# A change to a kernel

A Trainium2 kernel in raw Bass. Each change is traced through the code before it is run; then its result is given, and at the end why.

## The inputs

From the reference program:

~~~python
D_MODEL = 1024
BATCH = 1
SEQ = 256
DEPTH = 2
GRID_W = 64
CTX_LEN = 256
EPS = 1e-6
N_BRANCH = 4
BRANCH_W = 512
POOL_GROUPS = 4
POOL_GC = BRANCH_W // POOL_GROUPS
POOL_WINDOWS = (2, 4, 8, 16)
DIFF_HEADS = 4
DIFF_DH = 64
DIFF_DV = BRANCH_W // DIFF_HEADS
DIFF_QBLOCK = 128
ROPE_BASE = 10000.0
SGU_GROUPS = 4
SGU_GC = BRANCH_W // SGU_GROUPS
SGU_CHUNK = 128
NA_HEADS = 8
NA_DH = BRANCH_W // NA_HEADS
NA_WIN_R = 8
NA_WIN_C = 16
N_EXPERTS = 16
EC_CAPACITY = 2
D_EXPERT = 1024
COL_SIZES = (
    DIFF_HEADS * 2 * DIFF_DH,
    BRANCH_W,
    BRANCH_W,
    BRANCH_W,
    DIFF_HEADS * 2 * DIFF_DH,
    BRANCH_W,
    BRANCH_W,
    BRANCH_W,
    BRANCH_W,
    N_BRANCH * D_MODEL,
)
KV_COLS = sum(COL_SIZES[:4])
IN_COLS = sum(COL_SIZES)
kernel_name = "hybrid_gated_branch_dit_block"
_drawn_inputs = setup_inputs
def setup_inputs(seed: int = 0) -> dict:
    key = jax.random.key(seed)
    ks = jax.random.split(key, 24)
    nrm = lambda k, shape, s: jax.random.normal(k, shape, jnp.float32) * s
    D, L, E, F = D_MODEL, DEPTH, N_EXPERTS, D_EXPERT
    return {
        'x': nrm(ks[0], (BATCH, SEQ, D), 1.0),
        'c': nrm(ks[1], (BATCH, D), 1.0),
        'ctx': nrm(ks[2], (BATCH, CTX_LEN, D), 1.0),
        'c_ctx': nrm(ks[3], (D,), 1.0),
        'w_mod': nrm(ks[4], (L, D, 6 * D), 0.5 * D ** -0.5),
        'b_mod': nrm(ks[5], (L, 6 * D), 0.02),
        'norm1_g': 1.0 + nrm(ks[6], (L, D), 0.02),
        'norm2_g': 1.0 + nrm(ks[7], (L, D), 0.02),
        'w_in': nrm(ks[8], (L, D, IN_COLS), D ** -0.5),
        'pool_w': nrm(ks[9], (L, POOL_GROUPS, POOL_GC, POOL_GC), POOL_GC ** -0.5),
        'pool_scale': 1.0 + nrm(ks[10], (L, BRANCH_W), 0.1),
        'diff_lambda': nrm(ks[11], (L, 4, DIFF_DH), 0.1),
        'diff_subln_g': 1.0 + nrm(ks[12], (L, DIFF_DV), 0.02),
        'sgu_norm_g': 1.0 + nrm(ks[13], (L, BRANCH_W), 0.02),
        'sgu_w': nrm(ks[14], (L, SGU_GROUPS, SGU_CHUNK, SGU_CHUNK), SGU_CHUNK ** -0.5),
        'sgu_b': 1.0 + nrm(ks[15], (L, SGU_GROUPS, SGU_CHUNK), 0.1),
        'na_rpb': nrm(ks[16], (L, NA_HEADS, 2 * NA_WIN_R - 1, 2 * NA_WIN_C - 1), 0.1),
        'w_br': nrm(ks[17], (L, N_BRANCH, BRANCH_W, D), BRANCH_W ** -0.5),
        'w_out': nrm(ks[18], (L, D, D), D ** -0.5),
        'router_w': nrm(ks[19], (L, D, E), D ** -0.5),
        'moe_w1': nrm(ks[20], (L, E, D, F), D ** -0.5),
        'moe_w3': nrm(ks[21], (L, E, D, F), D ** -0.5),
        'moe_w2': nrm(ks[22], (L, E, F, D), F ** -0.5),
        'final_g': 1.0 + nrm(ks[23], (D,), 0.02),
    }
def setup_inputs(seed=0):
    import zlib
    import numpy as np
    out = dict(_drawn_inputs(seed))
    spreads = {}
    factors = {'norm1_g': 5.33,
     'norm2_g': 5.848,
     'diff_lambda': 3.451,
     'diff_subln_g': 8.0,
     'sgu_norm_g': 8.0,
     'sgu_b': 3.22,
     'na_rpb': 8.0,
     'final_g': 2.908}
    for name, (base, spread) in spreads.items():
        noise = np.random.default_rng([zlib.crc32(name.encode()), seed]).standard_normal(out[name].shape)
        drawn = base * np.exp(spread * noise) if base else spread * noise
        out[name] = __import__('jax').numpy.asarray(drawn.astype(out[name].dtype))
    for name, factor in factors.items():
        out[name] = (out[name] * factor).astype(out[name].dtype)
    return out
~~~

## The kernel

This version passes the check below. Parts that the changes do not touch are left out, as marked.

~~~python
import math
from contextlib import ExitStack
import numpy as np
import concourse.bass as bass
from concourse import mybir
D = 1024
T = 256
L = 2
GRID_W = 64
NBR = 4
E = 16
CAP = 2 * T // E
# ... lines 13 to 16 left out
KD = D // 128
# ... lines 18 to 24 left out
GROUPS = [("su", "f", 3584), ("sv", "t", 4096), ("pz", "f", 3072), ("dk", "f", 0), ("dv", "t", 512),
# ... lines 26 to 31 left out
NC_ALL = NW + NBR * KD + KD
MERGE_ORDER = (0, 2, 1, 3)
C_ID, C_SELC = 0, 128
# ... lines 35 to 77 left out
        self.sem, self.per_layer = sem, per_layer
    def at(self, layer, count):
        return self.sem, sum(self.per_layer[:layer]) + count
def streams(l):
    return 2 if l < L - 1 else 1
def by_engine(units):
    n = {"act": 0, "dve": 0}
    for u in units:
# ... lines 86 to 88 left out
    return units, n
def w_units(l):
    units, later, nw, na, nt = [], [], 0, 0, 0
    for i, (name, kind, col) in enumerate(GROUPS):
        wide = name in KV or streams(l) == 2
        tiles = 4 if wide else 2
        for ch in range(4):
            q = 4 * i + ch
            if kind == "f":
                units.append(dict(kind="w", name=name, ch=ch, q=q, tokens=2 * T if wide else T, bank=nw % 4,
                                  by="act" if name == "su" or q % 2 else "dve"))
                nw += 1
            else:
                units.append(dict(kind="part", name=name, ch=ch, q=q, banks=[(nw + m) % 4 for m in range(tiles)]))
                if ch == 3:
                    for m in range(tiles):
                        nt += m < tiles - 1
                        units.append(dict(kind="tile", name=name, m=m, q=q, bank=(nw + m) % 4, last=m == tiles - 1,
                                          sums=nt, by="act" if name == "sv" or m % 2 else "dve"))
                    nw += tiles
            for u in later:
                units.append(dict(u, bank=4 + na % 4))
# ... lines 111 to 118 left out
    units += [dict(u, bank=4 + (na + n) % 4) for n, u in enumerate(later)]
    return by_engine(units)
def splits_here(u):
    return u["kind"] == "w" or (u["kind"] == "part" and u["ch"] < 3) or (u["kind"] == "tile" and u["last"])
# ... lines 123 to 127 left out
def tr_units(l):
    blocks = attention_blocks(l)
    nb = len(blocks)
    units = []
    for i in range(attention_slots(l)):
        if i >= 7 and (i - 7) % 4 == 0 and (i - 7) // 4 < nb // 8:
            units.append(dict(kind="o", g=(i - 7) // 4, by="act", slot=i))
        if 0 <= i - 1 < nb:
            units.append(dict(kind="p", b=i - 1, a=0, by="act", slot=i))
            if blocks[i - 1][0] == "na":
                units.append(dict(kind="p", b=i - 1, a=1, by="dve", slot=i))
    for t, u in enumerate(units):
        u["t"] = t
    return by_engine(units)
# ... lines 142 to 173 left out
def build(nc, A, out):
# ... lines 175 to 180 left out
    with ctx:
# ... lines 182 to 216 left out
        with ExitStack() as mixers:
            wr = sb("wr", [128, 2, 2, 1024], f32r, mixers)
            hTr = sb("hTr", [128, 2, KD, 2 * T], f32r, mixers)
# ... lines 220 to 222 left out
        PS = ctx.enter_context(nc.psum_tensor("PS", [128, 8, 512], f32))
# ... lines 224 to 265 left out
        ident = cst[:, C_ID:C_ID + 128]
# ... lines 267 to 281 left out
        at = work[:, 4:6, :]
# ... lines 283 to 294 left out
        consts_loaded = counter("consts_loaded")
# ... lines 296 to 308 left out
        scale_cols = counter("scale_cols")
# ... lines 310 to 320 left out
        NN = [2 * n for _, _, n in norms]
        sq_done = signal("sq_done", *NN)
        mean_done = signal("mean_done", norms[0][2], 0, norms[2][2], 0, 2)
        rstd_done = signal("rstd_done", *[n for _, _, n in norms[:4]], 2)
# ... lines 325 to 329 left out
        h_lo = signal("h_lo", 8, 8)
        w_hi = signal("w_hi", NC_ALL, NC_ALL)
        w_lo = signal("w_lo", NC_ALL, NC_ALL)
        chunk_sum = signal("chunk_sum", NC_ALL - 2, NC_ALL - 2)
        rw_scaled = signal("rw_scaled", 1, 1)
        WU = [w_units(l) for l in range(L)]
        aux_sum = signal("aux_sum", *[sum(u["kind"] in AUX for u in us) for us, _ in WU])
        tile_sum = signal("tile_sum", *[max(u.get("sums", 0) for u in us) for us, _ in WU])
        w_act = signal("w_act", *[n["act"] for _, n in WU])
        w_dve = signal("w_dve", *[n["dve"] for _, n in WU])
        dve_step = counter("dve_step")
# ... lines 341 to 355 left out
        tr_made = signal("tr_made", *[len(u) for u, _ in TU])
        at_act = signal("at_act", *[n["act"] for _, n in TU])
        at_dve = signal("at_dve", *[n["dve"] for _, n in TU])
# ... lines 359 to 464 left out
        for l in range(L):
            for q in range(NW + 2):
                item("chunk", l, q, w_lo.at(l, q + 1))
            done = MOD0 if l == 0 else 0
            for u in MERGE[l]:
                for m_, k in u["mod"][:-1]:
                    mod_item(l, done + m_, k)
                item("chunk", l, NW + u["n"] + 2, w_lo.at(l, NW + u["n"] + 3))
# ... lines 473 to 476 left out
            for k in range(2, KD):
                item("chunk", l, NW + NM + k, w_lo.at(l, NW + NM + k + 1))
# ... lines 479 to 489 left out
        def tr_banks(l):
            return [(s, kp) for s in range(2) for kp in range(4)]
        def mod_pairs(l):
            order = tr_banks(l)
            if l:
                return [(s, kp, n) for n, (s, kp) in enumerate(order)]
            return [(s, kp, order.index((s, kp))) for kp in range(4) for s in range(2)]
# ... lines 497 to 512 left out
        def last_of(units, name, kind):
            n = {"act": 0, "dve": 0}
            for u in units:
# ... lines 516 to 519 left out
        def _(sync):
# ... lines 521 to 524 left out
            def load_items(lo, hi):
                for n in range(lo, hi):
                    kind, l, idx, _ = items[n]
# ... lines 528 to 533 left out
                    elif kind == "br":
                        src = A["w_br"][l, idx]
                        dst = dst[:, 0:512]
                    elif idx < NW + NM:
# ... lines 538 to 571 left out
            for n, (kind, l, idx, _) in enumerate(items):
# ... lines 573 to 576 left out
            sync.dma_start(stay[:, :], A["stay"]).then_inc(consts_loaded, 16)
            sync.dma_start(cst[:, 0:C_FIRST], A["cst"][:, 0:C_FIRST]).then_inc(consts_loaded, 16)
# ... lines 579 to 583 left out
            sync.dma_start(cst[:, C_FIRST:], A["cst"][:, C_FIRST:]).then_inc(consts_loaded, 16)
            sync.dma_start(bm[:, :, :], A["gate_bias"][0]).then_inc(gate_bias_loaded[0], 16)
            for l in range(L):
# ... lines 587 to 594 left out
                def load_slot(i, n, first):
                    _, s, turn = e_place(l, n, first)
# ... lines 597 to 601 left out
                def load_extra(n):
# ... lines 603 to 606 left out
                    elif e == 1:
# ... lines 608 to 612 left out
                def load_last():
                    for g0 in range(0, G, 2):
                        for hh in range(2):
                            for g in (g0, g0 + 1):
                                n = 5 * G + g
                                _, s, turn = e_place(l, n, False)
# ... lines 619 to 635 left out
                for n in range(ESLOT + EXTRA[l], 6 * G):
                    load_slot(0, n, True)
                with sync.Fori(1, NP[l] - 1) as i:
                    for n in range(6 * G):
                        load_slot(i, n, False)
                for n in range(5 * G):
                    load_slot(NP[l] - 1, n, False)
                load_last()
                sync.wait_ge(extra_used, sum(EXTRA[:l + 1]))
            sync.wait_ge(e_freed[3], freed_before(L, 3))
            sync.dma_start(fin_gain, A["final_g"]).then_inc(consts_loaded, 16)
            out_v = out.rearrange("o (m p) d -> p (o m) d", p=128)
            for m in range(2):
                sync.wait_ge(fin_act, m + 1)
                sync.wait_ge(fin_dve, m + 1)
                sync.dma_start(out_v[:, m, :], fin_out[:, m * D:(m + 1) * D]).then_inc(out_stored, 16)
            sync.wait_ge(out_stored, 32)
        @block.tensor
        def _(pe):
            def mm(o, a, b, first, last):
                return nc.tensor.matmul(o, a, b, start=first, stop=last)
            def take(key):
                slot, use = item_at[key]
                pe.wait_ge(loaded[slot], 16 * (use + 1))
                return ring[:, slot, :]
            def three(o, wh, wl, ah, al, first, last, weights_move):
                if weights_move:
                    mm(o, ah, wh, first, False)
                    mm(o, ah, wl, False, False)
                    return mm(o, al, wh, False, last)
                mm(o, wh, ah, first, False)
                mm(o, wh, al, False, False)
                return mm(o, wl, ah, False, last)
            def mod_post(l, n):
                part = mod_of(l, n)[1]
                if part % 3 == 2:
                    return
                pe.wait_ge(*mod_part.at(l, n + 1))
                col = 256 + 32 * (part // 3) + 16 * (part % 3)
                turned = PS[:, 7, col:col + 16].rearrange("p (j c s) -> p c j s", j=PQ, c=2)
                for c in range(2):
                    half_row = modp[:, n % 2, c::2] if part > 2 else modp[:, n % 2, c * 128:(c + 1) * 128]
                    i = mm(turned[:, c, :, :], half_row, cst[:, C_SELC:C_SELC + 8], True, True)
                if l == 0 and n == 0:
                    i.then_inc(scale_cols, 1)
                elif part % 3 == 1 or (l == 0 and n < MOD0):
                    i.then_inc(mod_cols.sem, 1)
            def mod_chunk(l, n, k):
                if ("mod", l, KD * n + k) in item_at:
                    w = take(("mod", l, KD * n + k))
                else:
                    pe.wait_ge(late_loaded[k - NSLOT], 16 * (l + 1))
                    w = late_w[:, k - NSLOT, :]
                if k == 0:
                    if n:
                        pe.wait_ge(*mod_part.at(l, n))
                    if l == 0 and n == MOD0:
                        pe.wait_ge(*mod_ready.at(0, 1))
                    if n == (MOD0 if l == 0 else 0) + len(mod_steps(l)[0]):
                        pe.wait_ge(*mod_ready.at(l, 3 if l == 0 else 1))
                o = PS[:, mod_bank(l, n), 0:MQ]
                by_fours = w.rearrange("q (a p b c) -> q a b p c", a=2, b=2, c=2)
                for j in range(PQ):
                    if mod_of(l, n)[1] in (3, 4):
                        dst = o[32 * j:32 * j + 32, :].rearrange("q (p c) -> q p c", c=2)
                        src = by_fours[:, j // 2, j % 2, :, :]
                    else:
                        dst, src = o[32 * j:32 * j + 32, :], w[:, j * MQ:(j + 1) * MQ]
                    i = nc.tensor.matmul(dst, cond[:, k, :], src,
                                         start=(k == 0), stop=(k == KD - 1),
                                         tile_position=(0, 32 * j), skip_group_check=True)
                i.then_inc(mod_step.sem, 1)
            def transposes(l, banks):
                for s, kp in banks:
                    pe.wait_ge(*xn_ready.at(2 * l, 1 + max(tile_order(2 * l).index(2 * s + j) for j in range(2))))
                    for kk in range(2):
                        for j in range(2):
                            k = 2 * kp + kk
                            i = nc.tensor.transpose(PS[:, 4 * s + kp, kk * T + j * 128:kk * T + (j + 1) * 128],
                                                    xn[:, at_tile(2 * s + j), k * 128:(k + 1) * 128], ident)
# ... lines 716 to 741 stand in the diff
                        continue
                    if l and u["kind"] == "part" and u["q"] == 6:
                        transposes(l, tr_banks(l)[4:])
                    if u["kind"] == "part":
                        q = u["q"]
                        pe.wait_ge(*w_lo.at(l, q + 1))
                        for m, bank in enumerate(u["banks"]):
                            if u["ch"] == 0:
                                free(bank)
                            for kk in range(2):
                                k = 2 * u["ch"] + kk
                                i = three(PS[:, bank, :], wr[:, q % 2, 0, kk * 512:(kk + 1) * 512],
                                          wr[:, q % 2, 1, kk * 512:(kk + 1) * 512], hTr[:, 0, k, m * 128:(m + 1) * 128],
                                          hTr[:, 1, k, m * 128:(m + 1) * 128], k == 0, k == KD - 1, True)
                            if m == len(u["banks"]) - 1:
                                i.then_inc(chunk_sum.sem, 1)
                            elif u["ch"] == 3:
                                i.then_inc(tile_sum.sem, 1)
                        continue
# ... lines 761 to 772 stand in the diff
                                      wr[:, q % 2, 1, k * 128:(k + 1) * 128], hTr[:, 0, k, 0:u["tokens"]],
# ... lines 774 to 779 stand in the diff
                        for c in range(2):
                            i = mm(bank[:, c * T:(c + 1) * T], cst[:, C_PERM:C_PERM + 128],
                                   region[u["name"]][:, 2 * u["pair"] + c, 0:T], True, True)
                        i.then_inc(aux_sum.sem, 1)
                    elif u["kind"] == "pool":
                        g = u["g"]
                        pe.wait_ge(*pooled.at(l, g + 1))
                        mm(bank[:, 0:tok], par[:, P_POOLW + g * 128:P_POOLW + (g + 1) * 128],
                           region["pz"][:, g, 0:tok], True, True).then_inc(aux_sum.sem, 1)
                    else:
                        g = u["g"]
                        pe.wait_ge(par_loaded[l], 16)
                        pe.wait_ge(*v_norm.at(l, 2 * NS))
                        for m in range(2 * NS):
                            i = mm(bank[:, m * 128:(m + 1) * 128], region["sv"][:, m, g * 128:(g + 1) * 128],
                                   par[:, P_SGUW + g * 128:P_SGUW + (g + 1) * 128], True, True)
                        i.then_inc(aux_sum.sem, 1)
                for bank in range(4, 8):
                    free(bank)
                blocks, nb = BL[l], NB[l]
                tr, tr_n = TU[l]
                def score(b):
                    kind, s, qt, h = blocks[b]
                    q, k = (region["dq"], region["dk"]) if kind == "diff" else (region["nq"], region["nk"])
                    k0, nk = (0, 2 * T) if s == 0 else (T, T)
                    if b >= 1:
                        pe.wait_ge(*exps.at(l, b))
                    for a in range(2):
                        i = mm(PS[:, a, 0:nk], q[64 * a:64 * a + 64, h, s * T + qt * 128:s * T + (qt + 1) * 128],
                               k[64 * a:64 * a + 64, h, k0:k0 + nk], True, True)
                    i.then_inc(scores.sem, 1)
                def emptied(t):
                    if t >= 2:
                        o = tr[t - 2]
                        pe.wait_ge(*own(o, at_act, at_dve).at(l, o["nth"]))
                def turn(u):
                    b = u["b"]
                    nkt = 4 if blocks[b][1] == 0 else 2
                    pe.wait_ge(*probs.at(l, b + 1))
                    emptied(u["t"])
                    for kt in range(nkt):
                        i = nc.tensor.transpose(PS[:, 2 + u["t"] % 2, kt * 128:(kt + 1) * 128],
                                                p_t[:, b % 2, u["a"], kt * 128:(kt + 1) * 128], ident)
                    i.then_inc(tr_made.sem, 1)
                def values(b):
                    kind, s, qt, h = blocks[b]
                    nkt, m0 = (4, 0) if s == 0 else (2, 2)
                    g = b // 4
                    if b % 4 == 0 and g >= 1:
                        pe.wait_ge(*o_norm.at(l, g))
                    mine = [u for u in tr if u["kind"] == "p" and u["b"] == b]
                    for u in mine:
                        pe.wait_ge(*own(u, at_act, at_dve).at(l, u["nth"]))
                    c = slice(h * 128, (h + 1) * 128)
                    for kt in range(nkt):
                        keys = slice(kt * 128, (kt + 1) * 128)
                        if kind == "diff":
                            i = mm(PS[:, 4, c], at[:, mine[0]["t"] % 2, keys], region["dv"][:, m0 + kt, c],
                                   kt == 0, kt == nkt - 1)
                            continue
                        for u in mine:
                            f = h * 128 + u["a"] * 64
                            i = nc.tensor.matmul(PS[64 * u["a"]:64 * u["a"] + 64, 4, c], region["nv"][:, m0 + kt, f:f + 64],
                                                 at[:, u["t"] % 2, keys], start=(kt == 0), stop=(kt == nkt - 1),
                                                 tile_position=(0, 64 * u["a"]))
                    i.then_inc(pv.sem, 1)
                def turn_out(u):
                    pe.wait_ge(*o_norm.at(l, u["g"] + 1))
                    emptied(u["t"])
                    for c in range(4):
                        i = nc.tensor.transpose(PS[:, 2 + u["t"] % 2, c * 128:(c + 1) * 128],
                                                on[:, c * 128:(c + 1) * 128], ident)
                    i.then_inc(tr_made.sem, 1)
                def attention(slot):
                    if slot == 0:
                        pe.wait_ge(*w_act.at(l, counts["act"]))
                        pe.wait_ge(*w_dve.at(l, counts["dve"]))
                    for u in tr:
                        if u["slot"] == slot and u["kind"] == "o":
                            turn_out(u)
# ... lines 860 to 867 left out
                for u in MERGE[l]:
                    n, j, v = u["n"], NW + u["n"], u["v"]
                    for what, arg in unit_events(u):
                        if what == "gates":
                            if arg == 0:
                                pe.wait_ge(*w_lo.at(l, j + 1))
                                if n:
                                    pe.wait_ge(*sigs.at(l, n))
                            for k in range(arg * KD // 2, (arg + 1) * KD // 2):
                                i = three(PS[:, 5, 0:tok], wr[:, j % 2, 0, k * 128:(k + 1) * 128],
                                          wr[:, j % 2, 1, k * 128:(k + 1) * 128], hTr[:, 0, k, 0:tok],
                                          hTr[:, 1, k, 0:tok], k == 0, k == KD - 1, False)
                            if arg == 1:
                                i.then_inc(chunk_sum.sem, 1)
                        elif what == "proj":
# ... lines 883 to 890 left out
                            for k in range(4):
                                c = slice(k * 128, (k + 1) * 128)
                                if n < SPLIT:
                                    i = mm(PS[:, 6, 0:tok], br[:, c], branches[:, b, k, 0:tok], k == 0, k == 3)
                                else:
                                    i = three(PS[:, 6, 0:tok], wbr(n)[:, 0, c], wbr(n)[:, 1, c],
                                              br_hi_of[b][:, k, 0:tok], br_lo_of[b][:, k, 0:tok], k == 0, k == 3, False)
                            i.then_inc(projs.sem, 1)
                        elif what == "att":
                            attention(arg)
                        elif what == "cols":
# ... lines 902 to 907 left out
                def output(k, m):
                    j = NW + NM + k
                    for n in range(2):
                        if k == 0 and 2 * m + n == 6:
                            pe.wait_ge(*gated.at(l, NM))
                        i = three(PS[:, 2 * m + n, :], wr[:, j % 2, 0, n * 512:(n + 1) * 512],
                                  wr[:, j % 2, 1, n * 512:(n + 1) * 512], hTr[:, 0, k, m * 128:(m + 1) * 128],
                                  hTr[:, 1, k, m * 128:(m + 1) * 128], k == 0, k == KD - 1, True)
                        if k == KD - 1:
                            i.then_inc(mix_sum.sem, 1)
                        elif k < KD - 2 and m == NT[l] - 1 and n == 1:
                            i.then_inc(chunk_sum.sem, 1)
                for k in range(KD - 2):
                    pe.wait_ge(*w_lo.at(l, NW + NM + k + 1))
# ... lines 922 to 924 left out
                pe.wait_ge(*w_lo.at(l, NW + NM + KD - 1))
# ... lines 926 to 928 left out
                pe.wait_ge(*w_lo.at(l, NW + NM + KD))
# ... lines 930 to 935 left out
                def turn_rows(m):
                    pe.wait_ge(*chunk_added(l, 2 * m))
                    pe.wait_ge(*chunk_added(l, 2 * m + 1))
                    for k in range(KD):
                        i = nc.tensor.transpose(PS[:, 2 * m + k // 4, k % 4 * 128:(k % 4 + 1) * 128],
                                                paired(x[:, m, :], k), ident)
# ... lines 942 to 944 left out
                def quarters(bank, n, ms, weights, moving):
                    for k in range(KD):
                        for m in ms:
                            i = nc.tensor.matmul(PS[32 * m:32 * m + 2 * E, bank, 0:n], weights(m, k), moving(m, k),
                                                 start=(k == 0), stop=(k == KD - 1), tile_position=(0, 32 * m))
                    return i
                def keep_busy(n):
                    for _ in range(n):
                        mm(PS[:, 6, 0:256], ident, cst[:, C_COS:C_COS + 256], True, True)
# ... lines 954 to 982 left out
                for j in range(2):
                    i = nc.tensor.transpose(PS[0:NS * E, 1, j * 128:(j + 1) * 128],
                                            aff[:, j, 0:NS, :].rearrange("p a b -> p (a b)"), ident)
# ... lines 986 to 995 left out
                mm(PS[:, 3, 0:NS * E], cst[:, C_TRI:C_TRI + 128], msk[:, 0, 0:NS * E], True, True)
                mm(PS[:, 3, 32:32 + NS * E], cst[:, C_ONE:C_ONE + 128], msk[:, 0, 0:NS * E], True, False)
                mm(PS[:, 3, 32:32 + NS * E], cst[:, C_TRI:C_TRI + 128], msk[:, 1, 0:NS * E], False, True)\
# ... lines 999 to 1015 left out
                def turn_tokens(i):
                    for bk, copied in enumerate((tok_act, tok_dve)):
                        when(copied, 1, 1, i)
                        for k4 in range(4):
                            ins = nc.tensor.transpose(PS[:, 2 + bk, k4 * 128:(k4 + 1) * 128],
                                                      paired(toks, 4 * bk + k4), ident)
                        ins.then_inc(xs_made.sem, 1)
                def turn_weights(i):
                    when(selg_ready, NS, NS, i)
                    for j in range(2):
                        ins = nc.tensor.transpose(PS[:, 6, j * 128:(j + 1) * 128], selg[:, j, :], ident)
                    ins.then_inc(combT_made.sem, 1)
                def turn_hidden(i):
                    when(hid_ready, 2, 2, i)
                    for bk in range(2):
                        for k4 in range(4):
                            k = 4 * bk + k4
                            ins = nc.tensor.transpose(PS[:, bk, k4 * 128:(k4 + 1) * 128],
                                                      paired(hid, k), ident)
                        ins.then_inc(hidT_made.sem, 1)
                def expert(i, first, last, w, between=None):
                    bank, done_ = ((0, h1_sum), (2, h3_sum), (4, y_sum))[w]
                    src = xsT if w < 2 else hidT
                    n = 2 * G * w
                    for j in range(2):
# ... lines 1041 to 1043 left out
                        for two in range(0, G, 2):
                            for g in (two, two + 1):
# ... lines 1046 to 1048 left out
                                elif not halves:
                                    pe.wait_ge(e_loaded[s], i * (16 * G) + 16 * (loaded_before(l, s) + turn_ + 1))
                            for kk in range(4):
# ... lines 1052 to 1054 left out
                                for h in range(2):
                                    for g in (two, two + 1):
                                        extra, s, _ = e_place(l, n + g, first)
                                        space = espace[s] if extra is None else xspace[extra]
                                        for st in range(NS):
                                            r = st * W + g * CAP
                                            ins = nc.tensor.matmul(
                                                PS[r:r + CAP, bank + h, :], src[:, k, r:r + CAP],
# ... lines 1063 to 1069 left out
                    extra, s, _ = e_place(l, n - 1, first)
                    pe.sem_inc(e_freed[s] if extra is None else extra_used, 1)
                def combine(i, j):
                    when(combT_ready, 1, 1, i)
                    for h in range(2):
                        if j == 0:
                            when(y_ready, 2, h + 1, i)
                        elif NS == 2:
                            when(comb_x, 2 * NT[l], 2 * (h + 1), i)
                        for st in range(NS):
                            rows = slice(st * W, (st + 1) * W)
                            mm(PS[:, comb_bank(l, j, h) + st, :], combT[rows, j, :], ysb[rows, h * 512:(h + 1) * 512], True, True)\
# ... lines 1082 to 1106 left out
                if l == 0:
                    when(combT_ready, 1, 1, NP[l] - 1)
                    for j in range(2):
                        for h in range(2):
                            when(y_ready, 2, h + 1, NP[l] - 1)
                            for st in range(2):
                                rows = slice(st * W, (st + 1) * W)
                                mm(PS[:, last_bank(j, h, st), :], combT[rows, j, :], ysb[rows, h * 512:(h + 1) * 512],
# ... lines 1115 to 1120 left out
        def _(act):
            act.wait_ge(consts_loaded, 32)
# ... lines 1123 to 1125 left out
            def high(l, j):
# ... lines 1127 to 1130 left out
                if j >= 2:
                    act.wait_ge(*chunk_sum.at(l, j - 1))
                nc.scalar.activation(wr[:, j % 2, 0, :], ring[:, slot, :], ACT.Copy).then_inc(w_hi.sem, 1)
# ... lines 1134 to 1147 left out
            def part_high(l, t):
# ... lines 1149 to 1152 left out
                    s, kp, _ = mod_pairs(l)[t]
                    nc.scalar.activation(hTr[:, 0, 2 * kp:2 * kp + 2, s * T:(s + 1) * T],
                                         htmp[:, t % 4, :].rearrange("p (k t) -> p k t", k=2), ACT.Copy)\
                        .then_inc(h_hi.sem, 1)
            def part_modulated(l, t):
                    s, kp, turned = mod_pairs(l)[t]
                    act.wait_ge(*xt_ready.at(l, turned + 1))
                    if t >= 4:
                        act.wait_ge(*h_lo.at(l, t - 3))
                    for kk in range(2):
                        k = 2 * kp + kk
                        ins = nc.scalar.activation(htmp[:, t % 4, kk * T:(kk + 1) * T],
                                                   PS[:, 4 * s + kp, kk * T:(kk + 1) * T],
# ... lines 1166 to 1178 left out
            def context_step(l, q):
                if q in (0, 1):
                    squares(2 * l, l - 1, q + 2, q + 3)
                elif q in (6, 8):
                    part_modulated(l, q - 2)
                elif q in (7, 9):
# ... lines 1185 to 1187 left out
            for l in range(L):
# ... lines 1189 to 1197 left out
                units, counts = WU[l]
                n_aux = 0
                for u in units:
# ... lines 1201 to 1207 left out
                    bank = PS[:, u["bank"], :]
                    if u["kind"] == "pool":
                        g = u["g"]
                        act.wait_ge(*aux_sum.at(l, n_aux))
                        nc.scalar.activation(region["pz"][:, g, 0:tok], bank[:, 0:tok], ACT.Copy,
                                             scale=par[:, P_PSC + g:P_PSC + g + 1]).then_inc(w_act.sem, 1)
                        continue
                    if u["kind"] == "tile":
                        act.wait_ge(*(chunk_sum.at(l, u["q"] + 1) if u["last"] else tile_sum.at(l, u["sums"])))
                        o, w = region[u["name"]][:, u["m"], :], 512
                    else:
                        act.wait_ge(*chunk_sum.at(l, u["q"] + 1))
                        w = u["tokens"]
                        o = region[u["name"]][:, u["ch"], 0:w]
                    if u["name"] in ("su", "sv"):
                        nc.scalar.activation(o, bank[:, 0:w], ACT.Gelu_apprx_tanh).then_inc(w_act.sem, 1)
                    elif u["name"] == "nq":
                        nc.scalar.activation(tiles_turned(o), query_tiles(bank[:, 0:w]), ACT.Copy, scale=0.125)\
                            .then_inc(w_act.sem, 1)
                    elif u["name"] == "dq":
                        nc.scalar.activation(o, bank[:, 0:w], ACT.Copy, scale=0.125).then_inc(w_act.sem, 1)
                    else:
                        nc.scalar.activation(o, bank[:, 0:w], ACT.Copy).then_inc(w_act.sem, 1)
                blocks, nb = BL[l], NB[l]
                tr, tr_n = TU[l]
                def attention(i_):
                    for u in tr:
                        if u["slot"] == i_ and u["kind"] == "o":
                            _, s, qt, _ = blocks[4 * u["g"]]
# ... lines 1237 to 1247 left out
                    elif (i_ - 5) % 4 == 0 and 0 <= g < NG[l]:
                        _, s, qt, _ = blocks[4 * g]
# ... lines 1250 to 1297 left out
                for u in MERGE[l]:
# ... lines 1299 to 1302 left out
                    for e, (what, arg) in enumerate(unit_events(u)):
# ... lines 1304 to 1307 left out
                        elif what == "gates" and arg == 1:
                            act.wait_ge(*chunk_sum.at(l, NW + n + 1))
# ... lines 1310 to 1321 left out
                for k in range(KD):
                    act.wait_ge(*merged.at(l, NM - KD + k + 1))
                    act.wait_ge(*chunk_sum.at(l, NW + NM))
                    nc.scalar.activation(hTr[:, 0, k, 0:tok], mT[l][:, k, :], ACT.Copy, scale=0.5).then_inc(m_hi.sem, 1)
# ... lines 1326 to 1397 left out
        def _(pool):
# ... lines 1399 to 1422 left out
            for l in range(L):
# ... lines 1424 to 1443 left out
                pool.wait_ge(consts_loaded, 48)
# ... lines 1445 to 1486 left out
        def _(dve):
# ... lines 1488 to 1492 left out
            def low(l, j):
                if j >= NC_ALL:
                    return
                slot, _ = item_at["chunk", l, j]
                dve.wait_ge(*w_hi.at(l, j + 1))
                nc.vector.tensor_tensor(wr[:, j % 2, 1, :], ring[:, slot, :], wr[:, j % 2, 0, :].bitcast(f32),
                                        ALU.subtract).then_inc(w_lo.sem, 1)
# ... lines 1500 to 1538 left out
            def part_low(l, t):
                    s, kp, _ = mod_pairs(l)[t]
                    dve.wait_ge(*h_hi.at(l, t + 1))
                    nc.vector.tensor_tensor(hTr[:, 1, 2 * kp:2 * kp + 2, s * T:(s + 1) * T],
                                            htmp[:, t % 4, :].rearrange("p (k t) -> p k t", k=2),
                                            hTr[:, 0, 2 * kp:2 * kp + 2, s * T:(s + 1) * T].bitcast(f32),
                                            ALU.subtract).then_inc(h_lo.sem, 1)
            def part_modulated(l, t):
                    s, kp, turned = mod_pairs(l)[t]
                    dve.wait_ge(*xt_ready.at(l, turned + 1))
                    if t >= 4:
                        dve.wait_ge(*h_lo.at(l, t - 3))
                    for kk in range(2):
                        k = 2 * kp + kk
                        ins = nc.vector.tensor_scalar(htmp[:, t % 4, kk * T:(kk + 1) * T],
                                                      PS[:, 4 * s + kp, kk * T:(kk + 1) * T],
# ... lines 1555 to 1572 left out
            def context_step(l, q):
                if q == 2:
                    mean_square(2 * l, 1)
                elif q in (3, 4):
                    normalise(2 * l, 1, (q - 3,))
                elif q in (6, 8):
                    part_modulated(l, q - 1)
                elif q in (7, 9):
                    part_low(l, q - 3)
                    part_low(l, q - 2)
            dve.wait_ge(consts_loaded, 32)
# ... lines 1584 to 1594 left out
            for l in range(L):
# ... lines 1596 to 1618 left out
                dve.wait_ge(consts_loaded, 48)
                units, counts = WU[l]
                n_aux = 0
                sv_last = last_of(units, "sv", "tile")
                for u in units:
# ... lines 1624 to 1628 left out
                    if u.get("by") == "dve":
                        bank = PS[:, u["bank"], :]
                        if u["kind"] == "rope":
# ... lines 1632 to 1635 left out
                            step(nc.vector.tensor_tensor(turned, bank.rearrange("p (a b) -> p a b", a=2), sin2, ALU.mult))
# ... lines 1637 to 1639 left out
                        elif u["kind"] == "f":
# ... lines 1641 to 1644 left out
                            step(nc.vector.scalar_tensor_tensor(
                                out=t_.rearrange("p (m q) -> p m q", q=128),
                                in0=bank[:, 0:tok].rearrange("p (m q) -> p m q", q=128),
# ... lines 1648 to 1651 left out
                        else:
                            if u["kind"] == "tile":
                                dve.wait_ge(*(chunk_sum.at(l, u["q"] + 1) if u["last"] else tile_sum.at(l, u["sums"])))
                                o, w = region[u["name"]][:, u["m"], :], 512
                            else:
                                dve.wait_ge(*chunk_sum.at(l, u["q"] + 1))
                                w = u["tokens"]
                                o = region[u["name"]][:, u["ch"], 0:w]
                            if u["name"] == "nq":
                                nc.vector.tensor_scalar(tiles_turned(o), query_tiles(bank[:, 0:w]), 0.125, None, ALU.mult)\
                                    .then_inc(w_dve.sem, 1)
                            elif u["name"] == "dq":
                                nc.vector.tensor_scalar(o, bank[:, 0:w], 0.125, None, ALU.mult).then_inc(w_dve.sem, 1)
                            else:
                                nc.vector.tensor_copy(o, bank[:, 0:w]).then_inc(w_dve.sem, 1)
# ... lines 1667 to 1746 left out
                def projection_low(n):
                    if n >= NM:
                        return
                    slot, _ = item_at["br", l, n]
# ... lines 1751 to 1754 left out
                def merged_low(k):
                    dve.wait_ge(*m_hi.at(l, k + 1))
                    nc.vector.scalar_tensor_tensor(out=hTr[:, 1, k, 0:tok], in0=mT[l][:, k, :], scalar=0.5,
                                                   in1=hTr[:, 0, k, 0:tok].bitcast(f32), op0=ALU.mult,
                                                   op1=ALU.subtract).then_inc(m_lo.sem, 1)
                for u in MERGE[l]:
# ... lines 1761 to 1765 left out
                    for e, ((what, arg), after) in enumerate(zip(events, events[1:] + [(None, None)])):
# ... lines 1767 to 1772 left out
                        elif what == "proj":
# ... lines 1774 to 1792 left out
                        elif what == "cols":
# ... lines 1794 to 1796 left out
                        elif what == "mod":
# ... lines 1798 to 1966 left out
            dve.wait_ge(consts_loaded, 64)
# ... lines 1968 to 1978 left out
def input_blocks(w):
    rows = w.reshape(L, KD, 128, -1).transpose(0, 2, 1, 3)
    blocks = np.empty((L, NW + NBR * KD, 128, KD * 128), np.float32)
    for q in range(NW):
        _, form, c = GROUPS[q // 4]
# ... lines 1984 to 2032 left out
    d.update(w_in=input_blocks(a["w_in"]), w_br=branch_blocks(a["w_br"]), na_rpb=position_bias(a["na_rpb"]))
    d.update(par=par, stay=stay, cst=shape_constants(), gate_bias=gate_bias, final_g=np.ascontiguousarray(wide(a["final_g"])))
# ... lines 2035 to 2046 left out
~~~

## The check

Each version is built for the chip and then run in the instruction-level simulator with its race detector on. The run must end, and the outputs must be finite and agree with the reference within bounds. A version can fail by a data race, a semaphore race, a deadlock, NaN or inf, wrong values, a read of memory that it has not written, or a refusal by the build. The simulator fills memory that was never written with NaN and refuses most reads of bytes that still belong to an earlier tile.

## Change 1, to the kernel above

~~~diff
--- before.py
+++ after.py
@@ -716,26 +716,44 @@
                     i.then_inc(xt_ready.sem, 1)
             pe.wait_ge(consts_loaded, 32)
             pe.wait_ge(cond_ready, 2)
+            def keep_warm(n):
+                for _ in range(n):
+                    mm(PS[:, 7, 0:128], ident, ident, True, True)
             for k in range(KD):
                 mod_chunk(0, 0, k)
-            transposes(0, tr_banks(0)[0:6])
+                if k > 2:
+                    transposes(0, tr_banks(0)[k - 3:k - 2])
             mod_chunk(0, 1, 0)
             mod_post(0, 0)
+            transposes(0, tr_banks(0)[5:6])
             for k in range(1, KD):
                 mod_chunk(0, 1, k)
+                keep_warm(2)
             mod_post(0, 1)
+            keep_warm(4)
             pe.wait_ge(*mod_ready.at(0, 1))
             for l in range(L):
                 NS = streams(l)
                 tok = NS * T
                 transposes(l, tr_banks(l)[6:] if l == 0 else tr_banks(l)[:4])
-                pe.wait_ge(consts_loaded, 48)
                 units, counts = WU[l]
                 held = {}
                 def free(bank):
                     if bank in held:
                         o = held[bank]
                         pe.wait_ge(*own(o, w_act, w_dve).at(l, o["nth"]))
+                def first_chunks(*us):
+                    for c, kp in ((0, 0), (0, 1), (1, 0), (0, 2), (1, 1), (0, 3), (1, 2), (1, 3)):
+                        if kp == 0:
+                            pe.wait_ge(*w_lo.at(0, c + 1))
+                        if c == 0:
+                            pe.wait_ge(*h_lo.at(0, 2 * kp + 2))
+                        for k in (2 * kp, 2 * kp + 1):
+                            i = three(PS[:, us[c]["bank"], 0:us[c]["tokens"]], wr[:, c, 0, k * 128:(k + 1) * 128],
+                                      wr[:, c, 1, k * 128:(k + 1) * 128], hTr[:, 0, k, 0:us[c]["tokens"]],
+                                      hTr[:, 1, k, 0:us[c]["tokens"]], k == 0, k == KD - 1, False)
+                        if kp == 3:
+                            i.then_inc(chunk_sum.sem, 1)
                 for u in units:
                     if u["kind"] == "tile":
                         held[u["bank"]] = u
@@ -761,12 +779,15 @@
                     free(u["bank"])
                     held[u["bank"]] = u
                     bank = PS[:, u["bank"], :]
-                    if u["kind"] == "w":
+                    if u["kind"] == "w" and l == 0 and u["q"] < 2:
+                        if u["q"] == 0:
+                            first_chunks(u, units[1])
+                    elif u["kind"] == "w":
                         q = u["q"]
                         pe.wait_ge(*w_lo.at(l, q + 1))
                         for k in range(KD):
                             if q == 0 and k % 2 == 0:
-                                pe.wait_ge(*h_lo.at(l, k + 2 if l == 0 else k // 2 + 1))
+                                pe.wait_ge(*h_lo.at(l, k // 2 + 1))
                             if l and q == 12 and k == 0:
                                 pe.wait_ge(*h_lo.at(l, 8))
                             i = three(bank[:, 0:u["tokens"]], wr[:, q % 2, 0, k * 128:(k + 1) * 128],
@@ -774,6 +795,7 @@
                                       hTr[:, 1, k, 0:u["tokens"]], k == 0, k == KD - 1, False)
                         i.then_inc(chunk_sum.sem, 1)
                     elif u["kind"] == "rope":
+                        pe.wait_ge(consts_loaded, 48)
                         for v in units:
                             if v["kind"] == "w" and v["name"] == u["name"] and v["ch"] // 2 == u["pair"]:
                                 pe.wait_ge(*own(v, w_act, w_dve).at(l, v["nth"]))
~~~

### Trace

1. Hunks, in order.
 - `keep_warm(n)` is new: plain fp32 matmuls `mm(PS[:, 7, 0:128], ident, ident, True, True)`, in PSUM bank 7, all 128 partitions, with no semaphore.
 - Transposes 0 to 4 (banks 0 to 4) move between `mod_chunk(0, 0, k)` for k = 3..7. Transpose 5 (bank 5) goes after `mod_post(0, 0)`.
 - `keep_warm(2)` follows each of `mod_chunk(0, 1, 1..7)`, and `keep_warm(4)` follows `mod_post(0, 1)`.
 - `pe.wait_ge(consts_loaded, 48)` leaves the layer start and reappears in the rope arm.
 - `first_chunks` interleaves chunks 0 and 1 of layer 0. It touches banks `us[c]["bank"]`, `wr[:, c]`, `hTr`, `w_lo`, `h_lo` and `chunk_sum`. The old q loop keeps only the layer-1 form of its `h_lo` wait.

2. Transposes first. `tr_banks(0)` is (0,0),(0,1),(0,2),(0,3),(1,0),(1,1),(1,2),(1,3), and the bank is 4s+kp. At k=3 the slice is `[0:1]`, at k=5 `[2:3]`, at k=7 `[4:5]`; then `[5:6]`, then `[6:]`. Each entry appears once and in the old order, so `xt_ready` counts keep their meaning. The transposes placed before `mod_chunk(0,0,7)` are entries 0 to 3, all s=0. They need token tiles 0 and 1 through `xn_ready`. Entry 4 needs tiles 2 and 3, but only after chunk 7 has been issued. Could a producer of `xn` wait for `mod_step` first? Those producer lines are left out. The printed code shows no such wait.

3. Entry 5 follows `mod_post(0, 0)`, which waits `mod_part.at(0, 1)`. That requires eight `mod_step` increments and an evacuation, with no printed dependence on entry 5. The consumer `part_modulated(0, 3)` takes `turned` 5, that is (1,1), and waits `xt_ready.at(0, 6)`. Nothing printed closes a cycle.

4. `first_chunks(u, units[1])`: is `units[1]` chunk 1? GROUPS[0] is su of kind "f". After chunk 0, `for u in later` has an empty list from the initialisation, so nothing printed comes between. Banks are nw%4 = 0 and 1, with 512 tokens each, one full 2 KiB bank.
 Order is (0,0),(0,1),(1,0),(0,2),(1,1),(0,3),(1,2),(1,3).
 - First trip: waits `w_lo` 1 and `h_lo` 2. `mod_pairs(0)` gives t=0 as (0,0) and t=1 as (1,0), so both halves of k=0,1 are split and bank 0 has been read out. Writing bank 0 is ordered.
 - Third trip, c=1: waits `w_lo` 2. The preceding trip waited `h_lo` 4, covering t=2 (0,1), whose source is bank 1. Bank 1 is free.
 - Middle trip (1,1): needs k=2,3, again covered by `h_lo` 4.
 - Last trip (1,3): c=0, kp=3 has already waited `h_lo` 8.

5. `chunk_sum` goes to 1 at (0,3) and 2 at (1,3), in issue order, and PE matmuls complete in program order. `high(0, 2)` overwrites `wr[:, 0]` after `chunk_sum` 1, when chunk 0 has completed. `high(0, 1)` has j=1 and no such wait, so chunk 1's split does not depend on chunk 0's sum. Accumulation starts per bank at k=0, and the two groups lie in different banks, so neither clears the other's bits. At q=1 the loop only records `held`. Both units still receive their evacuation waits through `free` later.

6. Constants: `mod_post` uses `C_SELC` at column 128 and `keep_warm` uses `ident` at 0. Both are in the first constant load, as `C_ID, C_SELC = 0, 128` and the 32-count wait indicate, with C_FIRST itself not printed. `C_PERM` is read only in the rope arm among the unit arms shown, and that arm now has the 48 wait. Pool and SGU use `par`; SGU waits `par_loaded`, and pool waits `pooled`. Later uses of `cst` follow the rope units in PE order.

7. Now bank 7. `mod_post(0, 0)` writes `PS[:, 7, col:col + 16]` with col at least 256 and posts `scale_cols`. `mod_post(0, 1)` writes another such slice and posts `mod_cols.sem`. Are bytes shared with `keep_warm`, columns 0:128? Not with the turned columns. The `start=True` flag clears bits across the bank, but the turned matmuls are finished single groups, so their data survives.
 Bytes could be shared with the accumulator `PS[:, mod_bank(0, 1), 0:MQ]`; `mod_bank` is left out. If it were 7, each warm matmul of `keep_warm(2)` would overwrite columns 0:128 of a live sum. If it is 6, no bytes meet. The old code held back precisely transposes into banks 6 and 7 until `mod_ready.at(0, 1)`, which fits accumulator 6 and turned columns 7.

8. Who else is in bank 7 while the warm matmuls run? The turned columns exist for another engine to read, and their completion is announced by `scale_cols` and `mod_cols`. After `i.then_inc(mod_cols.sem, 1)` the PE issues `keep_warm(4)` immediately and only then waits `mod_ready.at(0, 1)`. The reader starts on the same `mod_cols` increment. Nothing printed orders those four matmul writes against its read, in either direction.
 A similar gap follows `scale_cols`: the PE issues transpose 5, chunk 1 and `keep_warm(2)`, with no wait for the scale reader.

9. Do disjoint columns excuse this? The Trainium skill's PSUM page says a TensorE write and a VectorE or ScalarE read in one bank and 32-partition quadrant collide whichever columns they touch, and GpSimd cannot read PSUM. The warm output spans every quadrant. The old sequence respected this: bank 7 was not written between `mod_post(0, 1)` and `mod_ready`, and `mod_chunk` waits on `mod_ready.at(0, 1)` at n == MOD0 before the next parts.
 The reader's own line is left out, but its memory is fixed by `turned`.

10. Weighing. The chunk interleaving, transpose order and moved constant wait close. The remaining fault is unordered access to bank 7: `keep_warm(4)` against the reader of the modulation columns, and earlier `keep_warm(2)` against the reader of the scale columns. A wrong value would need `mod_bank(0, 1)` to be 7, which is less likely. The forecast is a reported PSUM bank conflict near the start of layer 0; a pass would require the check to look only at bytes.

Verdict before the run: it fails with a data race (chance of passing: 17 in 100).

### Result

The version failed with a data race.

~~~text
PsumBankConflict: PSUM bank conflict (core 0): PE WRITE(PS) and the earlier DVE READ(PS) both use PSUM bank 7, partitions 0-31, and nothing orders them: the earlier instruction is DVE instruction #8 and engine PE is only synchronized with DVE instructions through #7.
Prior Instruction I-11134 : DVE TensorScalarPtr wait:S[scale_cols]>=1 out=[dt.float32@modA_set:[[32, 128], [1, 16]]] in=[dt.float32@PS_set+3856:[[4096, 128], [1, 2], [2, 8]], 1, dt.float32@stay_set+56:[[112, 128], [0, 2], [1, 8]]] op0=AluOpType.add reverse0=False op1=AluOpType.add reverse1=False apply_transpose=False is_tensor_scalar_addr=False is_scalar_tensor_tensor=True is_tensor_tensor_scan=False negate_second_output=False  update:S[dve_step]++1
Current Instruction I-1157 :  PE Matmult out=[dt.float32@PS_set+3584:[[4096, 128], [1, 128]]] in=[dt.float32@cst_set:[[1192, 128], [1, 128]], dt.float32@cst_set:[[1192, 128], [1, 128]]] start_tensor_calc=True stop_tensor_calc=True tile_size=(128, 128) tile_position=(0, 0) 
~~~

## Trying a fix

Step 8 found it: DVE #8 waits `scale_cols` and reads PS+3856, bank 7 column 272; the PE write at PS+3584 is `keep_warm(2)`, bank 7 column 0. PE is synchronized only through #7. Bank 5 has no reader until transpose 5, which then must follow every warm matmul.

~~~diff
--- before.py
+++ after.py
@@ -719,5 +719,5 @@
             def keep_warm(n):
                 for _ in range(n):
-                    mm(PS[:, 7, 0:128], ident, ident, True, True)
+                    mm(PS[:, 5, 0:128], ident, ident, True, True)
             for k in range(KD):
                 mod_chunk(0, 0, k)
@@ -726,5 +726,4 @@
             mod_chunk(0, 1, 0)
             mod_post(0, 0)
-            transposes(0, tr_banks(0)[5:6])
             for k in range(1, KD):
                 mod_chunk(0, 1, k)
@@ -732,4 +731,5 @@
             mod_post(0, 1)
             keep_warm(4)
+            transposes(0, tr_banks(0)[5:6])
             pe.wait_ge(*mod_ready.at(0, 1))
             for l in range(L):
~~~

All warm matmuls, `keep_warm(4)` included, now leave bank 7 alone. In bank 5 the PE's own order puts transpose 5 last, and its reader waits for the sixth `xt_ready`. The transpose order is unchanged. A deadlock would need `mod_part` or the shift columns to wait for transpose 5, which is unlikely because modulation needs those columns first. The remaining risk is a hidden fault in `first_chunks`, such as a split order in left-out lines. Chance of passing: 82 in 100.

The patched version passed the check.

The run confirms the bank and leaves the interleaved chunks and moved constant wait passing; it was not run on a chip. The patch cures the fault, as no warm matmul touches bank 7. It gives up issuing transpose 5 before the rest of chunk 1. The message names no `keep_warm` call, so "is `keep_warm(2)`" is likely. Bank 5 having no earlier reader, and modulation needing the columns first, rest partly on left-out lines.

## Why change 1 failed

The rule is the one that step 9 takes from the PSUM page: order between engines is owed for each bank and quadrant, not for each column. Before the change the PE issued nothing in bank 7 between `mod_post(0, 0)` and the next turned columns, so the PE needed no wait for the reader of the scale columns before those next columns.

A chip would be harmed if the two overlap in time. The skill page says such a collision raises `PSUM_COLLISION` and mostly gives the reader wrong data (not run).

The trace in hindsight. The forecast was right, and steps 8 and 9 decided it. The order of weight differs: step 8 puts `keep_warm(4)` first and calls the `scale_cols` case "a similar gap", but the message names the `scale_cols` reader, so the likely writer is `keep_warm(2)`.

The result settles the doubt about that reader, whose line was left out. It also rules out bank 7 for `mod_bank(0, 1)`, on which step 7 guessed 6: `mod_chunk(0, 1, 1)` is issued after `scale_cols` and before the first warm matmul, so in bank 7 it would have met the same unordered read, and in the kernel that passed as well. The result does not settle whether `keep_warm(4)` meets a second reader; step 8 assumed that one from unprinted lines.

To carry over. When filler matmuls are added between existing PE work, check every other engine's still unordered read or write of the same PSUM bank and quadrant, not only of the same columns, and count from the semaphore that starts that reader.
